# A change to a kernel

A Trainium2 kernel in raw Bass for eight cores. Each change is traced through the code before it is run; then its result is given, and at the end why.

## The inputs

From the reference program:

~~~python
D_MODEL = 1024
BATCH = 1
SEQ = 2048
DEPTH = 2
GRID_W = 64
CTX_LEN = 256
N_EVEN = (DEPTH + 1) // 2
N_ODD = DEPTH // 2
EPS = 1e-6
ROPE_BASE = 10000.0
RET_HEADS = 4
RET_DK = 128
RET_DV = 128
RET_QK_W = RET_HEADS * RET_DK
RET_W = RET_HEADS * RET_DV
RET_CHUNK = 128
POOL_GROUPS = 4
POOL_GC = 128
POOL_W = POOL_GROUPS * POOL_GC
POOL_WINDOWS = (2, 4, 8, 16)
EVEN_IN = 2 * RET_QK_W + 2 * RET_W + 2 * POOL_W
EVEN_OUT = RET_W + POOL_W
DIFF_HEADS = 8
DIFF_DH = 64
DIFF_DV = 2 * DIFF_DH
DIFF_QK_W = DIFF_HEADS * 2 * DIFF_DH
DIFF_W = DIFF_HEADS * DIFF_DV
ODD_IN = 2 * DIFF_QK_W + 2 * DIFF_W
Q_BLOCK = 128
kernel_name = "hybrid_retention_pool_diffattn_prefix_dit"
_drawn_inputs = setup_inputs
def setup_inputs(seed: int = 0) -> dict:
    key = jax.random.key(seed)
    ks = jax.random.split(key, 18)
    f32 = jnp.float32
    d = D_MODEL
    base_decay = jnp.log(-jnp.log1p(-(2.0 ** (-5.0 - jnp.arange(RET_HEADS, dtype=f32)))))
    return {
        "x": jax.random.normal(ks[0], (BATCH, SEQ, d), f32),
        "c": jax.random.normal(ks[1], (BATCH, d), f32),
        "ctx": jax.random.normal(ks[2], (BATCH, CTX_LEN, d), f32),
        "c_ctx": jax.random.normal(ks[3], (d,), f32),
        "ada_w": jax.random.normal(ks[4], (DEPTH, d, 3 * d), f32) * (0.5 * d ** -0.5),
        "ada_b": jax.random.normal(ks[5], (DEPTH, 3 * d), f32) * 0.01,
        "norm_pre": 1.0 + 0.05 * jax.random.normal(ks[6], (DEPTH, d), f32),
        "norm_post": 1.0 + 0.05 * jax.random.normal(ks[7], (DEPTH, d), f32),
        "ev_w_in": jax.random.normal(ks[8], (N_EVEN, d, EVEN_IN), f32) * d ** -0.5,
        "ev_w_out": jax.random.normal(ks[9], (N_EVEN, EVEN_OUT, d), f32) * EVEN_OUT ** -0.5,
        "ret_decay_logit": base_decay[None, None, :] + 0.05 * jax.random.normal(ks[10], (N_EVEN, 2, RET_HEADS), f32),
        "pool_w": jax.random.normal(ks[11], (N_EVEN, POOL_GROUPS, POOL_GC, POOL_GC), f32) * POOL_GC ** -0.5,
        "pool_scale": 1.0 + 0.1 * jax.random.normal(ks[12], (N_EVEN, POOL_W), f32),
        "od_w_in": jax.random.normal(ks[13], (N_ODD, d, ODD_IN), f32) * d ** -0.5,
        "od_w_out": jax.random.normal(ks[14], (N_ODD, DIFF_W, d), f32) * DIFF_W ** -0.5,
        "diff_lambda": 0.1 * jax.random.normal(ks[15], (N_ODD, 4, DIFF_DH), f32),
        "diff_subln": 1.0 + 0.05 * jax.random.normal(ks[16], (N_ODD, DIFF_DV), f32),
    }
def setup_inputs(seed=0):
    import zlib
    import numpy as np
    out = dict(_drawn_inputs(seed))
    spreads = {}
    factors = {'ada_b': 2.869, 'norm_post': 2.847, 'pool_scale': 3.073, 'diff_subln': 3.677}
    for name, (base, spread) in spreads.items():
        noise = np.random.default_rng([zlib.crc32(name.encode()), seed]).standard_normal(out[name].shape)
        drawn = base * np.exp(spread * noise) if base else spread * noise
        out[name] = __import__('jax').numpy.asarray(drawn.astype(out[name].dtype))
    for name, factor in factors.items():
        out[name] = (out[name] * factor).astype(out[name].dtype)
    return out
~~~

## The kernel

This version passes the check below. Parts that the changes do not touch are left out, as marked.

~~~python
import math
from contextlib import ExitStack
import numpy as np
import concourse.bass as bass
from concourse import mybir
F32 = mybir.dt.float32
F32R = mybir.dt.float32r
ALU = mybir.AluOpType
ACT = mybir.ActivationFunctionType
AX = mybir.AxisListType.X
P = 128
D = 1024
KC = D // P
# ... lines 14 to 36 left out
PASSES = [
# ... lines 38 to 47 left out
NP_ = len(PASSES)
# ... lines 49 to 108 left out
def build(nc, A, out):
# ... lines 110 to 112 left out
    qk0 = dram("qk0", (NT, P, D))
    vg0 = dram("vg0", (NT, P, D))
# ... lines 115 to 118 left out
    x1 = dram("x1", (T, D))
# ... lines 120 to 122 left out
    g1 = dram("g1", (OWN, D))
# ... lines 124 to 126 left out
    def weight_chunk(p, k):
        return w_in[p][0].rearrange("(k c) (m n) -> k c m n", c=P, n=D)[k, :, w_col[p], :]
    ctx = ExitStack()
    def sb(name, shape, dt=F32, at=ctx):
        return at.enter_context(nc.sbuf_tensor(name, shape, dt))
    def sem(name):
        return ctx.enter_context(nc.semaphore(name))
    with ctx:
# ... lines 135 to 142 left out
        gate_post = sb("gate_post", [P, 3, D])
# ... lines 144 to 171 left out
        ada = sb("ada", [P, ADA_SLOTS, 2 * D], at=setup_bufs)
# ... lines 173 to 177 left out
        whi[1] = sb("whi1", [P, KC, D], F32R, set1)
        wlo[1] = sb("wlo1", [P, KC, D], F32R, set1)
        mid = ExitStack()
        mid_start = nc.sbuf_bytes_remaining
        x_in = sb("x_in_s", [P, 2, D], at=mid)
        x_n = sb("x_n", [P, D], at=mid)
        x_sq_start = nc.sbuf_bytes_remaining
        x_sq = sb("x_sq", [P, D], at=mid)
        rope_in = sb("rope_in", [P, 2, 2 * P], at=mid)
        t_sin_start = nc.sbuf_bytes_remaining
        t_sin = sb("t_sin", [P, D], at=mid)
        yT_hi = sb("yT_hi", [P, KC, P], F32R, mid)
        yT_lo = sb("yT_lo", [P, KC, P], F32R, mid)
        idle_end = nc.sbuf_bytes_remaining
        w_raw = sb("w_raw", [P, W_SLOTS, D], at=mid)
        t_cos = sb("t_cos", [P, D], at=mid)
        kept_start = nc.sbuf_bytes_remaining
        y_out = sb("y_out", [P, 2, D], at=mid)
        a_start = nc.sbuf_bytes_remaining
        x_first = [part.bitcast(F32).rearrange("p k n -> p (k n)") for part in (yT_hi, yT_lo)]
        a_raw = sb("a_raw", [P, 2, KC, P], at=mid)
        a_hi, a_lo = [None, None], [None, None]
        for j in range(2):
            a_hi[j] = sb(f"a_hi{j}", [P, KC, P], F32R, mid)
            a_lo[j] = sb(f"a_lo{j}", [P, KC, P], F32R, mid)
            a_split = a_split if j else nc.sbuf_bytes_remaining
        mid_set0 = nc.sbuf_bytes_remaining
        set0 = ExitStack()
        whi[0] = sb("whi0", [P, KC, D], F32R, set0)
        wlo[0] = sb("wlo0", [P, KC, D], F32R, set0)
        mid_end = nc.sbuf_bytes_remaining
        set0.close()
        mid.close()
        ret = ExitStack()
        def skip_to(place, at):
            skipped = nc.sbuf_bytes_remaining - place
            assert skipped >= 0, "the buffers before it run into what is kept"
            if skipped:
                sb(f"kept_{place}", [P, skipped // 4], at=at)
        pg_in = sb("pg_in", [P, 2, D], at=ret)
        halo_in = sb("halo_in", [P, 2, P], at=ret)
        skip_to(x_sq_start, ret)
        back_in = sb("back_in", [P, 2, RH, P], at=ret)
        rel = sb("rel_s", [P, 4, P], at=ret)
        dec_rows = sb("dec_rows_s", [P, 2, P], at=ret)
        e_rel = sb("e_rel", [P, 2, RH, P], at=ret)
        q_dec = sb("q_dec", [P, 2, RH, P], at=ret)
        decay_mask = sb("decay_mask", [P, RH, P], at=ret)
        assert nc.sbuf_bytes_remaining >= idle_end, "the retention's tables are made while pass 2 runs"
        pool_own = sb("pool_own_s", [P, 3, PG, P], at=ret)
        pool_halo = sb("pool_halo_s", [P, 3, PG, 2, EDGE], at=ret)
        pool_w = sb("pool_w_s", [P, PG, P], at=ret)
        pool_scale = sb("pool_scale_s", [P, PG * P], at=ret)
        skip_to(kept_start + 4 * D, ret)
        qk_in = [sb("qk_in0", [P, D], at=ret), None]
        assert nc.sbuf_bytes_remaining == kept_start
        skip_to(mid_set0, ret)
        qk_in[1] = sb("qk_in1", [P, D], at=ret)
        vg_in = sb("vg_in", [P, 2, D], at=ret)
        fwd_state = sb("fwd_state", [P, 2, RH, P], at=ret)
        k_scaled = sb("k_scaled", [P, 2, RH, P], at=ret)
        qkT = sb("qkT", [P, 2, RH, P], at=ret)
        qT_dec = sb("qT_dec", [P, 2, 2, RH, P], at=ret)
        sc_masked = sb("sc_masked", [P, 2, RH, P], at=ret)
        head_sum = sb("head_sum", [P, RH], at=ret)
        head_mean = sb("head_mean", [P, RH], at=ret)
        o_cent = sb("o_cent", [P, RH, P], at=ret)
        o_sq = sb("o_sq", [P, RH, P], at=ret)
        head_var = sb("head_var", [P, RH], at=ret)
        head_var2 = sb("head_var2", [P, RH], at=ret)
        head_rstd = sb("head_rstd", [P, RH], at=ret)
        o_norm = sb("o_norm", [P, RH, P], at=ret)
        mix = sb("mix", [P, KC, P], at=ret)
        gate_scaled = sb("gate_scaled", [P, PG * P], at=ret)
        poolT = sb("poolT", [P, PG, P], at=ret)
        mixT_s = sb("mixT_s", [P, KC, P], at=ret)
        assert nc.sbuf_bytes_remaining >= mid_end, "retention runs past weight set 0"
        ret.close()
        set1.close()
        att = ExitStack()
        k_st = [None, None]
        prob = sb("prob", [P, 3, T], at=att)
        v_in = sb("v_in", [P, 2, NT, P], at=att)
        k_st[1] = sb("k_st1", [P, 2, T], F32R, att)
        g_in = sb("g_in", [P, 2, P], at=att)
        assert nc.sbuf_bytes_remaining == mid_start
        k_st[0] = sb("k_st0", [P, 2, T], F32R, att)
        assert nc.sbuf_bytes_remaining >= t_sin_start, "the first head's k comes in while pass 6 and pass 7 run"
        probT = sb("probT", [P, 3, 4, P], at=att)
        amax = sb("amax", [P, 2, 4], at=att)
        nbias = sb("nbias", [P, 2, 2], at=att)
        sums = sb("sums", [P, 2, 2, 3], at=att)
        den_part = sb("den_part", [P, 2], at=att)
        denom = sb("denom", [P, 2], at=att)
        lam_den = sb("lam_den", [P, 1], at=att)
        rden = sb("rden", [P, 2, 2], at=att)
        ratio = sb("ratio", [P, 2, 1], at=att)
        o_s = sb("o_s", [P, 2, P], at=att)
        o_sq1 = sb("o_sq1", [P, P], at=att)
        o_ss = sb("o_ss", [P, 2, 1], at=att)
        o_ms = sb("o_ms", [P, 2, 1], at=att)
        o_rstd = sb("o_rstd", [P, 2, 1], at=att)
        o_gated = sb("o_gated", [P, 2, P], at=att)
        skip_to(idle_end, att)
        q_st = [sb(f"q_st{x}", [P, 2, 2, P], F32R, att) for x in range(Q_SLOTS)]
        assert nc.sbuf_bytes_remaining >= kept_start + 4 * D, "the first two heads' q come into w_raw while pass 7 runs"
        skip_to(a_split, att)
        w_att = sb("w_att", [P, 2, D], at=att)
        assert nc.sbuf_bytes_remaining >= mid_set0, "attention runs into weight set 0"
        att.close()
        ps = ctx.enter_context(nc.psum_tensor("ps", [P, 8, HB], F32))
        y_ps = [ps[:, 2 * j:2 * j + 2, :] for j in range(2)]
        tp_ps = [ps[:, 4 + 2 * j:6 + 2 * j, :] for j in range(2)]
        s_const = sem("s_const")
        s_ada = [sem(f"s_ada{j}") for j in range(ADA_SLOTS)]
        s_ada_used = sem("s_ada_used")
        s_mod_rows = sem("s_mod_rows")
        s_mod_cols = sem("s_mod_cols")
        s_c_in = sem("s_c_in")
        s_c_rows = sem("s_c_rows")
        s_mod_in = [sem(f"s_mod_in{j}") for j in range(MOD_SLOTS)]
        s_mod = sem("s_mod")
        s_fin = sem("s_fin")
        s_diag = sem("s_diag")
        s_gate_ps = sem("s_gate_ps")
        s_gate = sem("s_gate")
        s_more = sem("s_more")
        s_set = sem("s_set")
        s_sete = sem("s_sete")
        s_stage = sem("s_stage")
        s_w_first = [sem(f"s_w_first{c}") for c in range(KC)]
        s_w_in = [sem(f"s_w_in{j}") for j in range(W_SLOTS)]
        s_own_a = [sem(f"s_own_a{j}") for j in range(QT)]
        s_own_x = [sem(f"s_own_x{j}") for j in range(QT)]
        s_w_hi = sem("s_w_hi")
        s_w_att_in = [sem(f"s_w_att_in{j}") for j in range(2)]
        s_w_lo_dve = sem("s_w_lo_dve")
        s_w_lo_pool = sem("s_w_lo_pool")
        s_a_in = [sem(f"s_a_in{j}") for j in range(2)]
        s_x_in = [sem(f"s_x_in{j}") for j in range(2)]
        s_x_first = [sem(f"s_x_first{j}") for j in range(2)]
        s_rope_in = [sem(f"s_rope_in{j}") for j in range(2)]
        s_ss = sem("s_ss")
        s_ms = sem("s_ms")
        s_rstd = sem("s_rstd")
        s_xn = sem("s_xn")
        s_xT = sem("s_xT")
        s_mo = sem("s_mo")
        s_hi = sem("s_hi")
        s_split = sem("s_split")
        s_mm = sem("s_mm")
        s_tsin = sem("s_tsin")
        s_y = sem("s_y")
        s_y2 = sem("s_y2")
        s_yTp = sem("s_yTp")
        s_yTh = sem("s_yTh")
        s_yTs = sem("s_yTs")
        s_st = [sem(f"s_st{j}") for j in range(2)]
        s_hst = [sem(f"s_hst{j}") for j in range(2)]
        s_yst = sem("s_yst")
        s_ss2 = sem("s_ss2")
        s_ms2 = sem("s_ms2")
        s_rstd2 = sem("s_rstd2")
        s_res = sem("s_res")
        block = ctx.enter_context(nc.Block())
        def is_norm(q):
            return q["src"] == "norm"
        def is_load(q):
            return q["src"] == "load"
        def is_rope(q):
            return q["post"] == "rope"
# ... lines 349 to 352 left out
        def keeps_T(q):
# ... lines 354 to 360 left out
        def chunks_loaded(p, i, j):
            if p + 1 >= NP_ - 1:
# ... lines 363 to 366 left out
            if i >= KC:
                return [(p + 2, c) for c in range(W_SLOTS)] if j == 1 and p + 2 < NP_ - 1 and short(p + 1) else []
            return [(p + 1, i)] if j == 1 else []
        def chunks_split(p, i, j):
            if p + 1 >= NP_ - 1:
# ... lines 372 to 375 left out
        def split_on_dve(p, c):
            return c % 2 == 0 if p == 0 else short(p - 1) and p < NP_ - 1
# ... lines 378 to 385 left out
        def is_own(p):
            return p < NP_ and bool(PASSES[p].get("own"))
        def base(p, want=lambda q: True):
            return tiles_before(p, want)
        def yT_stored(n):
            return 32 * min(n, NT) + 64 * max(n - NT, 0)
# ... lines 392 to 398 left out
        def prepared(p):
            return p in (BACK + 1, NP_ - 1)
# ... lines 401 to 429 left out
        def act_setup(e):
# ... lines 431 to 445 left out
            e.activation(mod_rows[:, 0:D], mod_ps[:, 0:D], ACT.Copy).then_inc(s_mod_rows, 1)
# ... lines 447 to 466 left out
        def dve_setup(e):
# ... lines 468 to 496 left out
            e.tensor_copy(mod_rows[:, D:], mod_ps[:, D:]).then_inc(s_mod_rows, 1)
# ... lines 498 to 611 left out
        def sp_back_load(e, i, j):
            if i == 0 and j == 0:
                for s in s_st:
                    e.wait_ge(s, 8 * base(BACK, lambda r: not keeps_T(r)))
# ... lines 616 to 653 left out
        def wait_y_out_free(e, p, L, i, j, first):
            prev = PASSES[p] if not first else PASSES[p - 1] if p else None
            if prev is None:
                return
            if keeps_T(prev):
                e.wait_ge(s_yTp, base(p, keeps_T) + (0 if first else L - 1))
            else:
                e.wait_ge(s_st[j], 16 * (base(p, lambda q: not keeps_T(q)) // 2 + (0 if first else i)))
        def half(b):
            return slice(b * HB, (b + 1) * HB)
        def last_of_all(p, L):
            return (p, L) == (NP_ - 1, QT - 1)
        def act_reads(q):
            return q["post"] in ("gate", "silu")
        def wait_y_ps_free(e, p, L, j, first):
            prev = PASSES[p] if not first else PASSES[p - 1] if p else None
            if prev is None:
# ... lines 671 to 680 left out
        def early(p):
            return p < NP_ and is_load(PASSES[p]) and not is_resid(PASSES[p])
        def ahead(p):
            return 0 < p < NP_ and is_norm(PASSES[p])
# ... lines 685 to 690 left out
        def sp_load(e, p, L, i, j, first):
            q = PASSES[p]
            t0 = q["tiles"][0]
            if is_norm(q):
                if not first:
                    e.wait_ge(s_xn, base(p, is_norm) + L - 1)
                if ahead(p):
                    e.wait_ge(s_y, base(p) + j - 1)
                    e.wait_ge(s_st[j], 8 * base(p, lambda r: not keeps_T(r)))
# ... lines 700 to 711 left out
        def sp_x_first(e, p):
            for j in range(2):
                e.wait_ge(s_st[j], 16 * (base(p - 1, lambda r: not keeps_T(r)) // 2 + 1))
                e.dma_start(x_first[j], x1.rearrange("(t p) d -> t p d", p=P)[j]).then_inc(s_x_first[j], 16)
        def sp_late(e, p, L, i, j, first):
# ... lines 717 to 724 left out
            if is_resid(q) and p != NP_ - 1:
# ... lines 726 to 735 left out
        def sp_store(e, p, L, j):
            q = PASSES[p]
            if keeps_T(q):
                e.wait_ge(s_yTs, base(p, keeps_T) + L + 1)
                if q["name"] == "k1":
                    for x, part in enumerate((yT_hi, yT_lo)):
                        dst = kT1[:, :, x].rearrange("h d (t p) -> t d h p", p=P)[L]
                        e.dma_start(dst, part.bitcast(F32)[:, :, :]).then_inc(s_yst, 16)
                    return
                for dst, part in zip(qT1, (yT_hi, yT_lo)):
                    for x in range(2):
                        rows = dst[:, :, x].rearrange("h d (t p) -> t d h p", p=P)[L]
                        e.dma_start(rows, part.bitcast(F32)[:, :, :]).then_inc(s_yst, 16)
# ... lines 749 to 765 left out
            if dst is None:
# ... lines 767 to 771 left out
        def sp_pass(e, p):
# ... lines 773 to 780 left out
            def body(i, first, last):
                for j in range(2):
# ... lines 783 to 789 left out
                    elif not last:
                        sp_load(e, p, L + 2, i + 1, j, False)
                    if last and j == 1 and p == MOD_PASS - 1:
                        sp_conditionings(e)
                    if last and j == 0 and ahead(p + 1):
                        sp_x_first(e, p + 1)
                    if is_norm(q) and not (last and j == 1):
# ... lines 797 to 799 left out
                    if last and early(p + 1) and not is_own(p + 1):
# ... lines 801 to 803 left out
                    if not (last and j == 1):
# ... lines 805 to 809 left out
                    if p == BACK:
                        sp_ret_early(e, L)
                        if not (last and j == 1):
# ... lines 813 to 815 left out
            if p == NP_ - 2:
                sp_att_early(e, 1)
            pairs(p, body)
            if p == NP_ - 3:
# ... lines 820 to 851 left out
        def pool_main(e, p, L, i, j, first):
# ... lines 853 to 859 left out
            if is_resid(q):
# ... lines 861 to 866 left out
                if p == NP_ - 1:
# ... lines 868 to 871 left out
                cols = half(0) if last_of_all(p, L) else slice(0, D)
                e.tensor_tensor(y_out[:, j, cols], t_sin[:, cols], x_in[:, j, cols], ALU.add).then_inc(s_y, 1)
        def pool_pass(e, p):
            nt = PASSES[p]["tiles"][1]
            if p == NP_ - 1:
# ... lines 877 to 881 left out
            def body(i, first, last):
                for j in range(2):
                    if not last:
# ... lines 885 to 887 left out
                    if last and j == 1 and is_own(p + 1) and not is_own(p):
# ... lines 889 to 891 left out
                    if p == BACK and not (last and j == 1):
# ... lines 893 to 901 left out
        def act_square(e, p, i, j):
            x, loaded, count = x_tile(p, i, j)
            e.wait_ge(loaded, count)
            e.activation(x_sq[:, :], x, ACT.Square, scale=D ** -0.5, accum_out=ss[:, j])\
# ... lines 906 to 917 left out
        def act_hi(e, p, L, i, j):
            if is_norm(PASSES[p]):
                e.wait_ge(s_mo, base(p, is_norm) + L + 1)
            elif p == NP_ - 1:
# ... lines 922 to 929 left out
        def act_main(e, p, L, i, j, first):
            q = PASSES[p]
            y = y_ps[j].rearrange("p b n -> p (b n)")
            if L and keeps_T(q):
                act_yT(e, p, L - 1)
            if L == 0 and keeps_T(PASSES[p - 1]):
# ... lines 936 to 944 left out
            if is_resid(q):
                e.wait_ge(s_y, base(p) + L)
                e.wait_ge(s_mm, 2 + base(p) + L + 1)
                e.activation(t_cos[:, :], y, ACT.Square, scale=D ** -0.5, accum_out=ss2[:, j]).then_inc(s_ss2, 1)
        def act_yT(e, p, L):
            nT = base(p, keeps_T) + L
            ge(e, s_yst, yT_stored(nT))
            e.wait_ge(s_yTp, nT + 1)
            e.activation(yT_hi[:, :, :], tp_ps[1].rearrange("p b (k n) -> p (b k) n", n=P), ACT.Copy).then_inc(s_yTh, 1)
        def act_pass(e, p):
# ... lines 955 to 959 left out
            def body(i, first, last):
                for j in range(2):
# ... lines 962 to 969 left out
                    elif not (last and j == 1):
                        act_look(e, p, L + 1, i + j, 1 - j, not last)
# ... lines 972 to 975 left out
                    if last and ahead(p + 1):
# ... lines 977 to 999 left out
        def dve_mo(e, p, L, i, j, stream):
            q = PASSES[p]
            if is_norm(q):
# ... lines 1003 to 1008 left out
                for k in range(KC):
                    last = e.tensor_scalar(a_raw[:, j, k, :], xT[:, k, :], scale[:, l, k, stream:stream + 1],
                                           shift[:, l, k, stream:stream + 1], ALU.mult, ALU.add)
                last.then_inc(s_mo, 1)
# ... lines 1013 to 1015 left out
        def dve_main(e, p, L, i, j, first):
# ... lines 1017 to 1020 left out
            if is_rope(q):
# ... lines 1022 to 1025 left out
                c = rope_in[:, j, 0:hd].unsqueeze(1).to_broadcast([P, D // hd, hd])
# ... lines 1027 to 1031 left out
                for b in range(2):
                    sv = s[:, :, b, :].unsqueeze(1).to_broadcast([P, D // hd, 2, hd // 4])
                    last = e.tensor_tensor(tv[:, :, :, b, :], yv[:, :, :, 1 - b, :], sv, ALU.mult)
                last.then_inc(s_tsin, 1)
            if q["post"] in ("gate", "copy"):
                w = HB if q["post"] == "gate" else D
                wait_y_out_free(e, p, L, i, j, first)
                if q["post"] == "gate":
                    e.wait_ge(s_y2, base(p, act_reads) + L + 1)
                e.wait_ge(s_mm, 2 + base(p) + L + 1)
                e.tensor_copy(y_out[:, j, 0:w], y[:, 0:w]).then_inc(s_y, 1)
            if q["post"] == "silu":
                wait_y_out_free(e, p, L, i, j, first)
                e.wait_ge(s_y2, base(p, act_reads) + L + 1)
                e.tensor_tensor(y_out[:, j, :].rearrange("p (h d) -> p h d", d=P),
                                t_cos.rearrange("p (h d) -> p h d", d=P),
                                subln[:, 1:2, :].to_broadcast([P, AH, P]), ALU.mult).then_inc(s_y, 1)
            if is_resid(q):
                g = 2 if q["layer"] else 0 if first else 1
                e.wait_ge(s_y, base(p) + L)
                nr = base(p, is_resid) + L
                e.wait_ge(s_rstd2, nr + 1)
                if last_of_all(p, L):
                    for b in range(2):
                        e.scalar_tensor_tensor(out=t_sin[:, half(b)], in0=y[:, half(b)], scalar=rstd2[:, j],
                                               in1=gate_post[:, g, half(b)], op0=ALU.mult, op1=ALU.mult).then_inc(s_res, 1)
                    e.wait_ge(s_own_x[j], 16)
                    e.wait_ge(s_res, nr + 2)
                    e.tensor_tensor(y_out[:, j, half(1)], t_sin[:, half(1)], x_in[:, j, half(1)], ALU.add)\
                        .then_inc(s_res, 1)
                    return
                e.scalar_tensor_tensor(out=t_sin[:, :], in0=y, scalar=rstd2[:, j], in1=gate_post[:, g, :],
                                       op0=ALU.mult, op1=ALU.mult).then_inc(s_res, 1)
        def dve_yT(e, p, L):
            nT = base(p, keeps_T) + L
            ge(e, s_yst, yT_stored(nT))
            e.wait_ge(s_yTh, nT + 1)
            e.tensor_tensor(yT_lo[:, :, :], tp_ps[1].rearrange("p b (k n) -> p (b k) n", n=P), yT_hi[:, :, :],
                            ALU.subtract).then_inc(s_yTs, 1)
        def dve_pass(e, p):
            if p == 3:
                e.wait_ge(s_gate, len(GATES))
            if p == 0:
                dve_mo(e, 0, 0, 0, 0, 0)
                first_lo(e, 0)
                dve_lo(e, 0, 0, 0)
                for c in range(2, KC, 2):
                    first_lo(e, c)
                    if c == 2:
                        dve_mo(e, 0, 1, 0, 1, 0)
            elif not early(p) and not ahead(p) and not prepared(p):
                dve_look(e, p, 0, 0, 0, 0)
            def body(i, first, last):
                for j in range(2):
                    L = 2 * i + j
                    if short(p) and j == 1:
                        for c in chunks_split(p, i, j):
                            weights_lo(e, p + 1, c)
                    if p == 0 and L == 0:
                        dve_lo(e, 0, 1, 1)
                    elif p == BACK + 1 and L == 0:
                        pass
                    elif not (last and j == 1):
                        dve_look(e, p, L + 1, i + j, 1 - j, 0 if first and j == 0 else 1)
                    elif early(p + 1) or ahead(p + 1):
                        dve_look(e, p + 1, 0, 0, 0, 0)
                    if p == BACK and not (first and j == 0):
                        dve_back(e, L - 1, 1 - j)
                    if short(p) and j == 0:
                        for c in chunks_split(p, i, j):
                            weights_lo(e, p + 1, c)
                    if p == MOD_PASS:
# ... lines 1104 to 1111 stand in the diff
                        dve_yT(e, p - 1, PASSES[p - 1]["tiles"][1] - 1)
                    dve_main(e, p, L, i, j, first)
            if p == BACK:
                e.wait_ge(s_xn, base(p, is_norm))
                e.memset(x_sq[:, 0:HB], 0.0).then_inc(s_b_S, 1)
            pairs(p, body)
        def pe_xT(e, p, L):
            nn = base(p, is_norm) + L
            ge(e, s_mo, nn)
            e.wait_ge(s_xn, nn + 1)
            xT = tp_ps[0].rearrange("p b (k n) -> p (b k) n", n=P)
            for k in range(KC):
                last = e.transpose(xT[:, k, :], x_n[:, k * P:(k + 1) * P], ident[:, :])
            last.then_inc(s_xT, 1)
        def pe_yT(e, p, L, j):
            nT = base(p, keeps_T) + L
            ge(e, s_yTs, nT)
            e.wait_ge(s_y, base(p) + L + 1)
            y = tp_ps[1].rearrange("p b (k n) -> p (b k) n", n=P)
            for k in range(KC):
                last = e.transpose(y[:, k, :], y_out[:, j, k * P:(k + 1) * P], ident[:, :])
            last.then_inc(s_yTp, 1)
        def pe_tile(e, p, L, j, first, last_tile):
            q = PASSES[p]
            wait_y_ps_free(e, p, L, j, first)
            e.wait_ge(s_split, 2 + base(p) + L + 1)
            hi, lo = whi[p % 2], wlo[p % 2]
            for k in range(KC):
                if p == 0 and L == 0:
                    e.wait_ge(*weights_done(0, k))
                for a, w in ((a_hi[j], hi), (a_hi[j], lo), (a_lo[j], hi)):
                    for b in range(2):
                        mm = e.matmul(y_ps[j][:, b, :], a[:, k, :], w[:, k, b * HB:(b + 1) * HB],
                                      start=(k == 0 and a is a_hi[j] and w is hi),
                                      stop=(k == KC - 1 and a is a_lo[j]))
                if k == 5 and L and keeps_T(q):
                    pe_yT(e, p, L - 1, 1 - j)
                if k == 5 and L == 0 and keeps_T(PASSES[p - 1]):
                    pe_yT(e, p - 1, PASSES[p - 1]["tiles"][1] - 1, 1)
                if k == (3 if ahead(p) and L == 1 else 1) and is_norm(q) and not last_tile:
                    pe_xT(e, p, L + 1)
                if k == 1 and last_tile and ahead(p + 1):
                    pe_xT(e, p + 1, 0)
                if k == 3 and p == MOD_PASS + 1 and L == 0:
                    pe_gate(e, 2)
                if k == 1 and p == BACK + 1 and L == 0:
                    turn_mix_ret(e, NT - 2)
                if k == 6 and p == BACK + 1 and L == 0:
                    turn_mix_ret(e, NT - 1)
                    stage_left(e)
                if k == 5 and p == NP_ - 1 and L == 0:
                    pe_att_end(e)
                    stage_left(e)
                if k == 3 and p == BACK and not (first and j == 0):
                    pe_back(e, L - 1, 1 - j)
            mm.then_inc(s_mm, 1)
            if prepared(p) and L == 0:
                stage_over(e, 2 if p == BACK + 1 else 4)
        def pe_pass(e, p):
            nt = PASSES[p]["tiles"][1]
            if p:
                e.wait_ge(*weights_done(p, KC - 1))
            def body(i, first, last):
                for j in range(2):
                    pe_tile(e, p, 2 * i + j, j, first, last and j == 1)
# ... lines 1177 to 1181 left out
        s_rv = sem("s_rv")
# ... lines 1183 to 1254 left out
        def dve_ret_early(e, L):
# ... lines 1256 to 1259 left out
            e.tensor_tensor(e_rel[:, 1], e_rel[:, 1], rel[:, 3:4, :].to_broadcast([P, RH, P]), ALU.mult).then_inc(s_rv, 1)
            e.wait_ge(s_rv, 1)
            e.tensor_tensor(decay_mask[:, :, :], decay_mask[:, :, :], e_rel[:, 1], ALU.add).then_inc(s_rv, 1)
# ... lines 1263 to 1498 left out
        s_S = sem("s_S")
        s_mx = sem("s_mx")
# ... lines 1501 to 1507 left out
        s_Te = sem("s_Te")
        s_pv = sem("s_pv")
        s_o1 = sem("s_o1")
        s_osq = sem("s_osq")
        s_oms = sem("s_oms")
        s_ors = sem("s_ors")
        s_og = sem("s_og")
        S_ps = ps[:, 0:5, :].rearrange("p b n -> p (b n)")
        T_ps = [ps[:, 5 + b, :].rearrange("p (k n) -> p k n", n=P) for b in range(2)]
        O_ps = ps[:, 7, 0:P]
        KPH = 2
        KS = T // KPH
        s_k0_in = [sem(f"s_k0_in{c}") for c in range(KPH)]
        v_in_s = v_in.rearrange("p a t d -> p a (t d)").rearrange("p a (s c) -> p a s c", c=NT * P // QT)
        kT1_s = kT1.rearrange("h (m d) x t -> h (d x) m t", m=2)
        qT1_s = [part.rearrange("h (m d) x (t n) -> h t (d x) m n", m=2, n=P) for part in qT1]
        v1_s = v1.rearrange("h p t d -> h p (t d)").rearrange("h p (s c) -> h s p c", c=NT * P // QT)
        g1_s = g1.rearrange("(t p) (h d) -> h t p d", p=P, d=P)
        def head_tile(u):
            return u // QT, u % QT
        def place(w, g):
            return NTO * w + (0 if w == NU else TORD[g])
        def bank(w, g):
            return 0 if w == NU else TORD[g] % 2
        def parity(h):
            return h & 1
        def units(body):
            for u in range(NU + 2):
                body(u, u % 2)
        def sp_att_q(e, u):
            h, t = head_tile(u)
            slot = u % Q_SLOTS
            for x, part in enumerate(qT1_s):
                e.dma_start(q_st[slot].bitcast(F32)[:, x], part[h, t]).then_inc(s_q_in[slot], 16)
        def sp_att_k(e, h):
            for c in range(KPH):
                cols = slice(c * KS, (c + 1) * KS)
                e.dma_start(k_st[parity(h)].bitcast(F32)[:, :, cols], kT1_s[h, :, :, cols])\
                    .then_inc(s_k_in[parity(h)] if h else s_k0_in[c], 16)
        def last_chunk(u):
            return u - 4 if 4 <= u < 4 + KC else None
        def sp_att_weights(e, u):
            c = last_chunk(u + 1)
            if c is not None:
                if c >= 2:
                    e.wait_ge(*weights_done(NP_ - 1, c - 2))
                e.dma_start(w_att[:, c % 2, :], weight_chunk(NP_ - 1, c)).then_inc(s_w_att_in[c % 2], 16)
        def act_att_weights(e, u):
            c = last_chunk(u)
            if c is not None:
                e.wait_ge(s_w_att_in[c % 2], 16 * (c // 2 + 1))
                e.activation(whi[0][:, c, :], w_att[:, c % 2, :], ACT.Copy).then_inc(s_w_hi, 1)
        def pool_att_weights(e, u):
            c = last_chunk(u)
            if c is not None:
                e.wait_ge(s_w_hi, KC * (NP_ - 1) + c + 1)
                e.tensor_tensor(wlo[0][:, c, :], w_att[:, c % 2, :], whi[0][:, c, :], ALU.subtract)\
                    .then_inc(weights_done(NP_ - 1, c)[0], 1)
        def sp_att_early_k(e):
            e.wait_ge(s_yst, yT_stored(base(6, keeps_T)))
            e.wait_ge(s_xT, base(8, is_norm))
            e.wait_ge(s_tsin, base(8, is_rope))
            sp_att_k(e, 0)
        def sp_att_early(e, t):
            e.wait_ge(s_yst, yT_stored(base(6, keeps_T) + t + 1))
# ... lines 1573 to 1581 stand in the diff
                    e.dma_start(v_in_s[:, parity(h), s], v1_s[h, s]).then_inc(s_v_in[parity(h)], 16)
            v(0)
            sp_stored(e, NP_ - 1)
            sp_att_k(e, 1)
            def body(u, j):
                if has(u, 1, NU - 1) and j == 0:
                    e.wait_ge(s_S, 2 * NMAX * u)
                    for x in range(QT):
                        if u + QT + x < NU:
                            sp_att_q(e, u + QT + x)
                sp_att_weights(e, u)
                if has(u, 1, NU - 1) and j == 0:
                    v(u // QT)
                    if u // QT + 1 < AH:
                        sp_att_k(e, u // QT + 1)
                if u < NU:
                    h, t = head_tile(u)
                    if has(u, 2, NU):
                        e.wait_ge(s_og, u - 1)
                    e.dma_start(g_in[:, j, :], g1_s[h, t]).then_inc(s_g_in[j], 16)
            units(body)
        def pool_att(e):
            def ratios(u, j):
                e.wait_ge(s_exp, NPART * (2 * u + 2))
                e.tensor_tensor(den_part[:, :], sums[:, j, :, 0], sums[:, j, :, 1], ALU.add).then_inc(s_c, 1)
                e.wait_ge(s_c, 5 * u + 1)
                e.tensor_tensor(denom[:, :], den_part[:, :], sums[:, j, :, 2], ALU.add).then_inc(s_c, 1)
                e.wait_ge(s_c, 5 * u + 2)
                e.tensor_tensor(rden[:, j, :], denom[:, :], minus_one[:, :], ALU.pow).then_inc(s_c, 1)
                e.tensor_tensor(lam_den[:, :], denom[:, 0:1], neg_lam[:, 0:1], ALU.mult).then_inc(s_c, 1)
                e.wait_ge(s_c, 5 * u + 4)
                e.tensor_tensor(ratio[:, j, :], lam_den[:, :], rden[:, j, 1:2], ALU.mult).then_inc(s_c, 1)
            def body(u, j):
                if has(u, 1, NU + 1):
                    ratios(u - 1, 1 - j)
                    e.wait_ge(s_c, 5 * u)
                    e.tensor_tensor(prob[:, 2, CUT:], prob[:, 2, CUT:], ratio[:, 1 - j, :].to_broadcast([P, T - CUT]),
                                    ALU.mult).then_inc(s_scaled, 1)
                    e.wait_ge(s_scaled, u)
                    e.tensor_tensor(prob[:, 1 - j, CUT:], prob[:, 2, CUT:], prob[:, 1 - j, CUT:], ALU.add)\
                        .then_inc(s_comb_p, 1)
                if has(u, 2, NU + 2):
                    e.wait_ge(s_osq, u - 1)
                    e.tensor_tensor(o_ms[:, j], o_ss[:, j], eps_col[:, 0:1], ALU.add).then_inc(s_oms, 1)
                    e.wait_ge(s_oms, u - 1)
                    e.tensor_tensor(o_rstd[:, j], o_ms[:, j], minus_half[:, 0:1], ALU.pow).then_inc(s_ors, 1)
                pool_att_weights(e, u)
            units(body)
        def turn(e, w, j, g):
            x = place(w, g)
            if g == 0:
                e.wait_ge(s_comb, w + 1)
            if g == 3:
                e.wait_ge(s_comb_p, w + 1)
            if g == "o":
                if has(w, 1, NU + 1):
                    e.wait_ge(s_og, w)
                else:
                    e.wait_ge(s_rv, 3)
            ge(e, s_Te, x - 1)
            dst = T_ps[bank(w, g)]
            if g == "o":
                t = e.transpose(dst[:, 0, :], o_gated[:, 1 - j, :], ident[:, :])
            else:
                for b, kt in enumerate(GROUPS[g]):
# ... lines 1647 to 1650 left out
        def pe_att(e):
# ... lines 1652 to 1654 left out
                    e.wait_ge(s_q_in[u % Q_SLOTS], 32 * (u // Q_SLOTS + 1))
                    if h:
                        e.wait_ge(s_k_in[parity(h)], 16 * KPH * ((h + 1) // 2))
                for c, (a, b) in enumerate(S_COLS):
                    if u == 0 and m == 0 and c in (0, 2):
                        e.wait_ge(s_y2, base(7, act_reads) + c // 2 + 1)
                    if u == 0 and m == 0:
                        for part in range(a // KS, (b + KS - 1) // KS):
                            e.wait_ge(s_k0_in[part], 16)
                    if c in between:
                        between[c]()
                    if c in (0, 2, 3):
                        ge(e, s_exp, NPART * (2 * u + m - 1) + (0, 0, 1, 2)[c] + 1 if has(u, 1, NU) or m else 0)
                    out_ = S_ps[:, a:b]
                    q, k = q_st[u % Q_SLOTS], k_st[parity(h)]
                    e.matmul(out_, q[:, 0, m, :], k[:, m, a:b], start=True, stop=False)
                    mm = e.matmul(out_, q[:, 1, m, :], k[:, m, a:b], start=False, stop=True)
                    if c != 3:
                        mm.then_inc(s_S, 1)
            def times_v(w, j, g):
                h, _ = head_tile(w)
                if g == 0:
                    e.wait_ge(s_v_in[parity(h)], 16 * QT * (h // 2 + 1))
                    ge(e, s_o1, w)
                e.wait_ge(s_Te, NTO * w + TORD[g] + 1)
                for b, kt in enumerate(GROUPS[g]):
                    mm = e.matmul(O_ps, probT[:, PT_SLOT[g], b, :], v_in[:, parity(h), kt, :],
                                  start=(kt == 0), stop=(kt == NT - 1))
                mm.then_inc(s_pv, 1)
            def body(u, j):
                old, new = has(u, 2, NU + 2), has(u, 1, NU + 1)
                def turn_3():
                    if old:
                        turn(e, u - 2, j, 3)
                def turn_4():
                    if old:
                        turn(e, u - 2, j, 4)
                def turn_0():
                    if new:
                        turn(e, u - 1, 1 - j, 0)
                if u < NU:
                    scores(u, j, 0, {2: turn_3})
                else:
                    turn_3()
                turn_4()
                if old:
                    turn(e, u - 2, j, "o")
                    for g in (2, 3, 4):
                        times_v(u - 2, j, g)
                if u < NU:
                    scores(u, j, 1, {3: turn_0})
                else:
                    turn_0()
                if new:
                    turn(e, u - 1, 1 - j, 1)
                    turn(e, u - 1, 1 - j, 2)
                    times_v(u - 1, 1 - j, 0)
                    times_v(u - 1, 1 - j, 1)
            units(body)
        def act_att(e):
            def leave(w, j, g):
                x = place(w, g)
                src = T_ps[bank(w, g)]
                if g == "o":
                    h, t = head_tile(max(w - 1, 0))
                    e.wait_ge(s_T, x + 1)
                    e.activation(a_raw[:, t, h, :], src[:, 0, :], ACT.Copy).then_inc(s_Te, 1)
                    return
                ge(e, s_pv, NG * w + (-1, 0, -2, 1, 2)[g])
                e.wait_ge(s_T, x + 1)
                n = len(GROUPS[g])
                e.activation(probT[:, PT_SLOT[g], 0:n, :], src[:, 0:n, :], ACT.Copy).then_inc(s_Te, 1)
            def exps(u, j, m):
                if m == 0 and has(u, 2, NU):
                    e.wait_ge(s_T, place(u - 2, 4) + 1)
                if m == 1:
                    ge(e, s_comb, u)
                    ge(e, s_comb_p, u)
                e.wait_ge(s_nb, 2 * u + m + 1)
                dst = prob[:, j if m == 0 else 2, :]
                for c, (a, b) in enumerate(PARTS):
                    e.activation(dst[:, a:b], S_ps[:, a:b], ACT.Exp, bias=nbias[:, j, m:m + 1],
                                 accum_out=sums[:, j, m, c:c + 1]).then_inc(s_exp, 1)
            def body(u, j):
                if has(u, 1, NU + 1):
                    exps(u - 1, 1 - j, 1)
                if has(u, 2, NU + 2):
                    for g in (2, 3, 4, "o"):
                        leave(u - 2, j, g)
                if u == NU + 1:
                    act_hi(e, NP_ - 1, 0, 0, 0)
                act_att_weights(e, u)
                if u < NU:
                    exps(u, j, 0)
                if has(u, 1, NU + 1):
                    leave(u - 1, 1 - j, 0)
                if has(u, 2, NU + 2):
                    e.wait_ge(s_o1, u - 1)
                    e.activation(o_sq1[:, :], o_s[:, j, :], ACT.Square, scale=P ** -0.5, accum_out=o_ss[:, j])\
                        .then_inc(s_osq, 1)
                if has(u, 1, NU + 1):
                    leave(u - 1, 1 - j, 1)
            units(body)
            leave(NU, 0, "o")
        def dve_att(e):
            def maxima(u, m):
                for c in range(NMAX):
                    a, b = MAX_PARTS[c]
                    e.wait_ge(s_S, NMAX * (2 * u + m) + c + 1)
                    e.tensor_reduce(amax[:, m, c:c + 1], S_ps[:, a:b], AX.X, ALU.max).then_inc(s_mx, 1)
            def bias(u, j, m):
                e.wait_ge(s_mx, NMAX * (2 * u + m + 1))
                e.tensor_reduce(nbias[:, j, m:m + 1], amax[:, m, :], AX.X, ALU.max, negate=True)\
                    .then_inc(s_nb, 1)
            def body(u, j):
                if u < NU:
                    maxima(u, 0)
                    bias(u, j, 0)
                if has(u, 1, NU + 1):
                    e.wait_ge(s_c, 5 * u)
                    e.scalar_tensor_tensor(out=prob[:, 1 - j, 0:CUT], in0=prob[:, 2, 0:CUT], scalar=ratio[:, 1 - j, :],
                                           in1=prob[:, 1 - j, 0:CUT], op0=ALU.mult, op1=ALU.add).then_inc(s_comb, 1)
                if u == NU + 1:
                    dve_look(e, NP_ - 1, 0, 0, 0, 0)
                if has(u, 2, NU + 2):
                    e.wait_ge(s_pv, NG * (u - 1))
                    e.tensor_scalar(o_s[:, j, :], O_ps, rden[:, j, 0:1], None, ALU.mult).then_inc(s_o1, 1)
# ... lines 1782 to 1787 stand in the diff
                    e.wait_ge(s_ors, u - 1)
                    e.scalar_tensor_tensor(out=o_gated[:, j, :], in0=o_s[:, j, :], scalar=o_rstd[:, j],
                                           in1=g_in[:, j, :], op0=ALU.mult, op1=ALU.mult).then_inc(s_og, 1)
            units(body)
        def sp_stored(e, p):
            for j, s in enumerate(s_st):
                halves = QT - 1 - j if p == NP_ else 0
                e.wait_ge(s, 8 * base(p, lambda r: not keeps_T(r)) + 16 * halves)
            if base(p, keeps_T):
                e.wait_ge(s_yst, yT_stored(base(p, keeps_T)))
        @block.sync
        def _(e):
            sp_setup(e)
            for p in range(3):
                sp_pass(e, p)
            stage_over(e, 1)
            sp_ret(e)
            stage_over(e, 2)
            for p in range(3, 8):
                sp_pass(e, p)
            stage_over(e, 3)
            sp_att(e)
            stage_over(e, 4)
            sp_pass(e, 8)
            sp_stored(e, 9)
        @block.scalar
        def _(e):
            act_setup(e)
            for p in range(3):
                act_pass(e, p)
            stage_end(e, 1)
            act_ret(e)
            stage_end(e, 2)
            for p in range(3, 8):
                act_pass(e, p)
            e.activation(exp_start[:, :], zero_col[:, :], ACT.Exp)
            stage_end(e, 3)
            act_att(e)
            stage_end(e, 4)
            act_pass(e, 8)
        @block.tensor
        def _(e):
            pe_setup(e)
            for p in range(3):
                pe_pass(e, p)
            stage_left(e)
            pe_ret(e)
            for p in range(3, 8):
                pe_pass(e, p)
            stage_left(e)
            pe_att(e)
            pe_pass(e, 8)
        @block.vector
        def _(e):
            dve_setup(e)
            for p in range(3):
                dve_pass(e, p)
            stage_end(e, 1)
            dve_ret(e)
            stage_end(e, 2)
            for p in range(3, 8):
                dve_pass(e, p)
            stage_end(e, 3)
            dve_att(e)
# ... lines 1852 to 1869 left out
def laid_out(inputs):
# ... lines 1871 to 1878 left out
    a["ada_w0"] = np.ascontiguousarray(np.asarray(inputs["ada_w"])[0, :, :2 * D])
# ... lines 1880 to 1883 left out
    first = CTX + core * OWN
    rows = np.arange(first, first + OWN, dtype=np.uint32).reshape(QT, P)
    return {"own_rows": np.ascontiguousarray(rows.T), "rope1_own": rope1[first // P:first // P + QT] * np.float32(ASCALE)}
def kernel(**inputs):
# ... lines 1888 to 1895 left out
    out = nc.dram_tensor("out_0", (OWN, D), F32, kind="ExternalOutput").ap()
# ... lines 1897 to 1899 left out
~~~

## The check

Each version is built for the chip and then run in the instruction-level simulator with its race detector on. The run must end, and the outputs must be finite and agree with the reference within bounds. A version can fail by a data race, a semaphore race, a deadlock, NaN or inf, wrong values, a read of memory that it has not written, or a refusal by the build. The simulator fills memory that was never written with NaN and refuses most reads of bytes that still belong to an earlier tile.

## Change 1, to the kernel above

~~~diff
--- before.py
+++ after.py
@@ -1104,8 +1104,6 @@
                         dve_mod(e, L)
                     if p == BACK:
                         dve_ret_early(e, L)
-                    if p == NP_ - 2 and L == 1:
-                        dve_att_early(e)
                     if L and keeps_T(PASSES[p]):
                         dve_yT(e, p, L - 1)
                     if L == 0 and keeps_T(PASSES[p - 1]):
@@ -1573,9 +1571,6 @@
             e.wait_ge(*weights_done(NP_ - 2, KC - 1))
             for u in range(t, Q_SLOTS, QT):
                 sp_att_q(e, u)
-        def dve_att_early(e):
-            e.wait_ge(s_yst, yT_stored(base(8, keeps_T)))
-            e.memset(o_gated[:, 1, :], 0.0).then_inc(s_rv, 1)
         def sp_att(e):
             def v(h):
                 for s in range(QT):
@@ -1782,6 +1777,9 @@
                 if u < NU:
                     maxima(u, 1)
                     bias(u, j, 1)
+                if u == 0:
+                    e.wait_ge(s_yst, yT_stored(base(8, keeps_T)))
+                    e.memset(o_gated[:, 1, :], 0.0).then_inc(s_rv, 1)
                 if has(u, 2, NU + 2):
                     e.wait_ge(s_g_in[j], 8 * (u - j))
                     ge(e, s_T, place(u - 3, "o") + 1)
~~~

### Trace

1. Hunk by hunk.
 - Hunk 1 removes the call `dve_att_early(e)` from pass 7 (`NP_ - 2`), tile L == 1, on VectorE.
 - Hunk 2 removes its definition: a wait on `s_yst` and the memset of `o_gated[:, 1, :]` that raises `s_rv`.
 - Hunk 3 puts the same wait and memset into `dve_att`'s `body` at u == 0, after `maxima(0, 1)` and `bias(0, 0, 1)`.
 No shape or semaphore is new.

2. Count of `s_rv`. The printed part of `dve_ret_early` raises it, waits for 1 and raises it again, giving 2. The memset makes 3, which `turn(..., "o")` awaits by `e.wait_ge(s_rv, 3)` for w = 0. There is still one memset, so the count holds.

3. Can the new place deadlock? For u = 0, VectorE needs `s_S` from `scores(0, 0, 0)` and `scores(0, 0, 1)`. PE issues both with `old` and `new` false, so no turn precedes them. The second waits for exps that need `s_nb` = 1, raised by `bias(0, 0, 0)`. The memset then awaits the q1 stores, issued by SP during the passes; SP itself awaits them in `sp_att_early(e, 1)` before pass 7's `pairs`. The first "o" turn is at u = 2. No cycle.

4. Readers and writers of slot 1. PE reads `o_gated[:, 1 - j, :]` at u = 2, j = 0: slot 1, after `s_rv` 3. VectorE overwrites slot 1 at u = 3, after `ge(e, s_T, place(0, "o") + 1)`. Both accesses stay ordered. The memset is an fp32 VectorE write to SBUF, as before.

5. The removed wait stood in pass 7, ahead of everything VectorE does in attention. Which attention buffers share bytes with what `s_yst` protects? T is 256 + 2048 = 2304. From `mid_start`: `x_in` 8192, `x_n` 4096, `x_sq` 4096, `rope_in` 2048, so `t_sin` starts at 18432, `yT_hi` at 22528, `yT_lo` at 26624. In `att`, `k_st[0]` takes 2 * 2304 * 4 = 18432 and ends at `t_sin`. `probT` takes 6144 and ends at 24576, inside `yT_hi`. `amax` starts there, then `nbias`, `sums` and the rest; `o_gated` follows. So `amax` and `nbias` lie in `yT_hi` too.

6. Who reads `yT_hi` last? The q1 stores of pass 6: `sp_store` issues four DMAs per tile, adding 64 to `s_yst`. The second tile's yT is made in pass 7 at L == 0 (`dve_yT(e, p - 1, ...)`). Its stores then read `yT_hi` and `yT_lo`. Full completion is `yT_stored(base(8, keeps_T))` = 32 * 18 + 64 * 2 = 704.

7. After the change, the first VectorE write there is `maxima(0, 0)`, c = 0: `e.wait_ge(s_S, 1)`, then `tensor_reduce(amax[:, 0, 0:1], ...)`. Wait for 704 comes only after both `maxima` and both `bias` calls. Does another chain give the order?
 - `scores(0, 0, 0)` awaits `s_q_in[0]`, `s_k0_in` and `s_y2`. The q load for t = 0 follows a wait for `base(6, keeps_T) + 1`, 640. The k load follows `yT_stored(base(6, keeps_T))`, 576. Neither covers the last 64.
 - `act_yT` and `dve_yT` for the last tile await 640 as well.
 - SP awaits 704 in `sp_att_early(e, 1)`, but what it loads is q for odd units, consumed by `scores(1, ...)`, later.
 - `stage_end(e, 3)` meets the compute engines. SP calls only `stage_over`, and PE calls `stage_left` and `stage_over` separately, which reads as signal and wait; SP then signals nothing. Their bodies are left out.

8. Could the DMAs be ordered by queue? The Trainium skill, "DMA: Bandwidth & Descriptors", says the completion semaphore is the ordering a kernel author has, and the full increment is what means done. A DMA issued earlier on SP is not thereby finished. So the `yT_hi` read is unordered with the `amax` write.

9. The same gap reaches ScalarE: `exps(0, 0, 0)` writes `sums` and `leave(0, 1, 0)` writes `probT`. The former precedes the memset; formerly VectorE's wait in pass 7 passed to ScalarE through stage 3.

10. Forecast. Values would probably be right, since the stores likely end long before. The race detector needs an ordering, and the printed lines give none between the last q1 store out of `yT_hi` and the first writes of `amax` and `nbias`. A data race is expected; the left-out stage helpers are the remaining doubt.

Verdict before the run: it fails with a data race (chance of passing: 10 in 100).

### Result

The version failed with a data race.

~~~text
RaceCondition: Single-core race (core 0)
WRITE(amax) without proper synchronization with prior op READ(yT_hi) that updates s_yst to 672, but this WRITE only waited on s_yst >= 640. The prior op is SDMA packets on HWDGE queue of SP (qSPDynamicHW) engines 0,1,2,3,4,5,6,7,8,9,10,11,12,13,14,15 (#673 on engine 0).
Prior Instruction I-1346 :  SP DMACopy out=[dt.float32@qT1_hi_set+384:[[512, 128], [65536, 8], [1, 128]]] in=[dt.float32@yT_hi_set:[[1024, 128], [128, 8], [1, 128]]] queue=qSPDynamicHW mode=Copy oob_is_err=True cce_op=AluOpType.bypass single_packet=False ant_dge_precooked=True  update:S[s_yst]+=16
Current Instruction I-14171 : DVE TensorReduce wait:S[s_S]>=1 out=[dt.float32@amax_set:[[8, 128], [1, 1]]] in=[dt.float32@ps_set:[[4096, 128], [1, 512]]] op=AluOpType.max axis=AxisListType.X  update:S[s_mx]++1
~~~

## Trying a fix

Step 7 found this: `amax` is written after `s_S` 1 with only 640 of `s_yst` known. The 672 is the tile-1 `yT_hi` store with x = 1. The moved wait stands too late; 704 must precede `maxima(0, 0)`, where `s_nb` passes it on to ScalarE.

~~~diff
--- before.py
+++ after.py
@@ -1763,4 +1763,6 @@
                     .then_inc(s_nb, 1)
             def body(u, j):
+                if u == 0:
+                    e.wait_ge(s_yst, yT_stored(base(8, keeps_T)))
                 if u < NU:
                     maxima(u, 0)
@@ -1779,5 +1781,4 @@
                     bias(u, j, 1)
                 if u == 0:
-                    e.wait_ge(s_yst, yT_stored(base(8, keeps_T)))
                     e.memset(o_gated[:, 1, :], 0.0).then_inc(s_rv, 1)
                 if has(u, 2, NU + 2):
~~~

All q1 stores complete before VectorE's first attention write. ScalarE's first exps await `s_nb`, and Pool's first ratios await `s_exp`, so both inherit 704. SP issues those stores before pass 7 and awaits 704 there itself, so no cycle arises. The memset stays in attention and `s_rv` still reaches 3. The remaining risk is a left-out line that relied on VectorE's wait in pass 7 through stage 3. Chance of passing: 91 in 100.

The patched version passed the check.

The run confirms that waiting for 704 ahead of `maxima(0, 0)` orders VectorE's writes and what ScalarE and Pool inherit; the patched version was not run on a chip. It cures the fault. The wait and the memset stay out of pass 7, but unit 0's `maxima` and `bias` can no longer overlap the last q1 stores. The two hunks, which move one wait, were tested only together.

## Why change 1 failed

A compute engine's write over bytes that a DMA issued by SP reads must be ordered after that DMA's completion, by its own wait or by one that it inherits. The rule follows from the buffer layout, in which the small attention buffers share bytes with `yT_hi`, and from the message.

Before the change `dve_att_early` waited for the full count on VectorE in pass 7, ahead of every attention write of VectorE. No other chain that reaches VectorE before its first write of `amax` covers the last stores.

On a chip the hazard is real: the Trainium skill's DMA page gives only the completion semaphore as ordering. A store could pick up maxima as q values (not run).

The trace in hindsight. The forecast was right, and step 7 decided it: the wait for 704 comes after the first write of `amax`, and the other chains reach only 640 or 576 by then. Steps 5 and 6 supply the overlap and the counts; both recount correctly.

Step 9 is false in "`leave(0, 1, 0)` writes `probT`" as part of "the same gap". At u = 1, j = 1 the call is `leave(0, 0, 0)`, and it is ordered even in the failing version, since `turn` for g == 0 waits for `s_comb` 1, which VectorE raises after the wait beside the memset. Its `sums` half stands as a likely second race, which the run did not report. In the patched version `s_nb` is raised after the wait for 704, so the write of `sums` is ordered.

Step 7's reading of the stage helpers rested on left-out lines; the message's 640 shows that stage 3 did not bring VectorE the full count.

To carry over. When a wait moves later on an engine, list every write between the old and new places, on that engine and on those that inherit the wait, and every read too if the awaited DMA writes. Check whether its bytes overlap what the wait protected, and whether another chain orders it, not only the instruction that the wait stood beside.
